# Start-up and tail rework: finer first weight steps, re-timed loads of x, shorter warm-up, and output stores spread over two queues

A Trainium2 kernel in Tile, reviewed for correctness before it was run.

## The reference

~~~python
import jax, jax.numpy as jnp
from jax import lax
import numpy as np
D_MODEL = 2048
BATCH = 1
SEQ = 256
DEPTH = 1
ATT_HEAD_DIM = 64
ATT_Q_HEADS = 16
ATT_KV_HEADS = 4
ATT_GROUP = ATT_Q_HEADS // ATT_KV_HEADS
WINDOW = 128
ATT_BLOCK = WINDOW
ATT_WIDTH = ATT_Q_HEADS * ATT_HEAD_DIM
KV_WIDTH = ATT_KV_HEADS * ATT_HEAD_DIM
POOL_WINDOWS = (2, 4, 8, 16)
POOL_GROUPS = len(POOL_WINDOWS)
POOL_WIDTH = D_MODEL // 2
POOL_GROUP_DIM = POOL_WIDTH // POOL_GROUPS
D_INNER = D_MODEL
SSM_HEAD_DIM = 64
SSM_HEADS = D_INNER // SSM_HEAD_DIM
SSM_GROUPS = 4
HEADS_PER_GROUP = SSM_HEADS // SSM_GROUPS
D_STATE = 128
CONV_K = 4
CHUNK = 128
CONV_CH = D_INNER + 2 * SSM_GROUPS * D_STATE
N_BRANCH = 3
D_FF = -(-8 * D_MODEL // (3 * 256)) * 256
EPS = 1e-6
IN_WIDTHS = (ATT_WIDTH, KV_WIDTH, KV_WIDTH, POOL_WIDTH, D_INNER, CONV_CH, SSM_HEADS, N_BRANCH * D_MODEL)
IN_COLS = sum(IN_WIDTHS)
kernel_name = 'hybrid_gated_swa_pool_ssd_block'
def split_points(widths):
    pts, acc = [], 0
    for w in widths[:-1]:
        acc += w
        pts.append(acc)
    return pts
def rmsnorm(x, w):
    xf = x.astype(jnp.float32)
    y = xf * lax.rsqrt(jnp.mean(xf * xf, axis=-1, keepdims=True) + EPS)
    return (y * w.astype(jnp.float32)).astype(x.dtype)
def sink_window_attention(q, k, v, sink):
    b, l = q.shape[0], q.shape[1]
    nb = l // ATT_BLOCK
    qb = q.reshape(b, nb, ATT_BLOCK, ATT_KV_HEADS, ATT_GROUP, ATT_HEAD_DIM)
    kb = k.reshape(b, nb, ATT_BLOCK, ATT_KV_HEADS, ATT_HEAD_DIM)
    vb = v.reshape(b, nb, ATT_BLOCK, ATT_KV_HEADS, ATT_HEAD_DIM)
    def with_prev(t):
        prev = jnp.pad(t[:, :-1], ((0, 0), (1, 0), (0, 0), (0, 0), (0, 0)))
        return jnp.concatenate([prev, t], axis=2)
    kk, vv = with_prev(kb), with_prev(vb)
    scores = jnp.einsum('bnqkgd,bnskd->bnkgqs', qb, kk).astype(jnp.float32) * (ATT_HEAD_DIM ** -0.5)
    blk = jnp.arange(nb)[:, None, None]
    qpos = blk * ATT_BLOCK + jnp.arange(ATT_BLOCK)[None, :, None]
    kpos = (blk - 1) * ATT_BLOCK + jnp.arange(2 * ATT_BLOCK)[None, None, :]
    diff = qpos - kpos
    mask = (diff >= 0) & (diff < WINDOW) & (kpos >= 0)
    scores = jnp.where(mask[None, :, None, None], scores, -jnp.inf)
    sink_l = sink.astype(jnp.float32).reshape(ATT_KV_HEADS, ATT_GROUP)[None, None, :, :, None, None]
    sink_l = jnp.broadcast_to(sink_l, scores.shape[:-1] + (1,))
    probs = jax.nn.softmax(jnp.concatenate([scores, sink_l], axis=-1), axis=-1)[..., :-1]
    out = jnp.einsum('bnkgqs,bnskd->bnqkgd', probs.astype(v.dtype), vv)
    return out.reshape(b, l, ATT_WIDTH)
def multiscale_pool(u, pool_w, pool_scale):
    b, l, _ = u.shape
    ug = u.reshape(b, l, POOL_GROUPS, POOL_GROUP_DIM).astype(jnp.float32)
    cs = jnp.cumsum(ug, axis=1)
    t = jnp.arange(l)
    means = []
    for gi, w in enumerate(POOL_WINDOWS):
        c = cs[:, :, gi]
        shifted = jnp.pad(c, ((0, 0), (w, 0), (0, 0)))[:, :l]
        cnt = jnp.minimum(t + 1, w).astype(jnp.float32)[None, :, None]
        means.append((c - shifted) / cnt)
    mixed = (jnp.stack(means, axis=2) - ug).astype(u.dtype)
    y = jnp.einsum('blgc,gcd->blgd', mixed, pool_w).reshape(b, l, POOL_WIDTH)
    return y * pool_scale
def ssd_mixer(z, xbc, dt_raw, conv_w, conv_b, dt_bias, a_log, d_skip, norm_w):
    b, l, _ = xbc.shape
    xbc = lax.conv_general_dilated(xbc, conv_w[:, None, :].astype(xbc.dtype), window_strides=(1,),
                                   padding=[(CONV_K - 1, 0)], dimension_numbers=('NWC', 'WIO', 'NWC'),
                                   feature_group_count=CONV_CH) + conv_b
    xbc = jax.nn.silu(xbc)
    nc = l // CHUNK
    xs = xbc[..., :D_INNER].astype(jnp.float32).reshape(b, nc, CHUNK, SSM_GROUPS, HEADS_PER_GROUP, SSM_HEAD_DIM)
    bm = xbc[..., D_INNER:D_INNER + SSM_GROUPS * D_STATE].astype(jnp.float32).reshape(b, nc, CHUNK, SSM_GROUPS, D_STATE)
    cm = xbc[..., D_INNER + SSM_GROUPS * D_STATE:].astype(jnp.float32).reshape(b, nc, CHUNK, SSM_GROUPS, D_STATE)
    dt = jax.nn.softplus(dt_raw.astype(jnp.float32) + dt_bias.astype(jnp.float32))
    dt = dt.reshape(b, nc, CHUNK, SSM_GROUPS, HEADS_PER_GROUP)
    a = -jnp.exp(a_log.astype(jnp.float32)).reshape(SSM_GROUPS, HEADS_PER_GROUP)
    a_cs = jnp.cumsum(dt * a, axis=2)
    xdt = xs * dt[..., None]
    seg = a_cs[:, :, :, None] - a_cs[:, :, None, :]
    causal = jnp.tril(jnp.ones((CHUNK, CHUNK), dtype=bool))
    decay = jnp.exp(jnp.where(causal[:, :, None, None], seg, -jnp.inf))
    cb = jnp.einsum('bclgn,bcsgn->bclsg', cm, bm)
    y_diag = jnp.einsum('bclsg,bclsge,bcsgep->bclgep', cb, decay, xdt)
    decay_to_end = jnp.exp(a_cs[:, :, -1:] - a_cs)
    states = jnp.einsum('bcsgn,bcsge,bcsgep->bcgepn', bm, decay_to_end, xdt)
    chunk_decay = jnp.exp(a_cs[:, :, -1])
    def step(h, inp):
        st, dec = inp
        return h * dec[..., None, None] + st, h
    h0 = jnp.zeros((b, SSM_GROUPS, HEADS_PER_GROUP, SSM_HEAD_DIM, D_STATE), jnp.float32)
    _, prev = lax.scan(step, h0, (jnp.moveaxis(states, 1, 0), jnp.moveaxis(chunk_decay, 1, 0)))
    prev = jnp.moveaxis(prev, 0, 1)
    y_off = jnp.einsum('bclgn,bcgepn,bclge->bclgep', cm, prev, jnp.exp(a_cs))
    y = y_diag + y_off + d_skip.astype(jnp.float32).reshape(SSM_GROUPS, HEADS_PER_GROUP)[:, :, None] * xs
    y = y.reshape(b, l, D_INNER)
    g = (y * jax.nn.silu(z.astype(jnp.float32))).reshape(b, l, SSM_GROUPS, D_INNER // SSM_GROUPS)
    g = g * lax.rsqrt(jnp.mean(g * g, axis=-1, keepdims=True) + EPS)
    return (g.reshape(b, l, D_INNER) * norm_w.astype(jnp.float32)).astype(z.dtype)
def setup_inputs(seed: int = 0) -> dict:
    key = jax.random.key(seed)
    ks = jax.random.split(key, 24)
    f32 = jnp.float32
    def nrm(k, shape, scale):
        return jax.random.normal(k, shape, f32) * scale
    dt0 = jnp.exp(jax.random.uniform(ks[6], (DEPTH, SSM_HEADS), f32, np.log(1e-3), np.log(1e-1)))
    dt_bias = dt0 + jnp.log(-jnp.expm1(-dt0))
    a_log = jnp.log(jax.random.uniform(ks[7], (DEPTH, SSM_HEADS), f32, 1.0, 16.0))
    return {
        'x': nrm(ks[0], (BATCH, SEQ, D_MODEL), 1.0),
        'ln1_w': 1.0 + nrm(ks[1], (DEPTH, D_MODEL), 0.05),
        'w_in': nrm(ks[2], (DEPTH, D_MODEL, IN_COLS), D_MODEL ** -0.5),
        'attn_sink': nrm(ks[3], (DEPTH, ATT_Q_HEADS), 0.5),
        'conv_w': nrm(ks[4], (DEPTH, CONV_K, CONV_CH), CONV_K ** -0.5),
        'conv_b': nrm(ks[5], (DEPTH, CONV_CH), 0.02),
        'dt_bias': dt_bias,
        'a_log': a_log,
        'd_skip': 1.0 + nrm(ks[8], (DEPTH, SSM_HEADS), 0.1),
        'ssm_norm_w': 1.0 + nrm(ks[9], (DEPTH, D_INNER), 0.05),
        'pool_w': nrm(ks[10], (DEPTH, POOL_GROUPS, POOL_GROUP_DIM, POOL_GROUP_DIM), POOL_GROUP_DIM ** -0.5),
        'pool_scale': 1.0 + nrm(ks[11], (DEPTH, POOL_WIDTH), 0.1),
        'w_attn_br': nrm(ks[12], (DEPTH, ATT_WIDTH, D_MODEL), ATT_WIDTH ** -0.5),
        'w_pool_br': nrm(ks[13], (DEPTH, POOL_WIDTH, D_MODEL), POOL_WIDTH ** -0.5),
        'w_ssm_br': nrm(ks[14], (DEPTH, D_INNER, D_MODEL), D_INNER ** -0.5),
        'w_out': nrm(ks[15], (DEPTH, D_MODEL, D_MODEL), D_MODEL ** -0.5),
        'ln2_w': 1.0 + nrm(ks[16], (DEPTH, D_MODEL), 0.05),
        'w_gate_up': nrm(ks[17], (DEPTH, D_MODEL, 2 * D_FF), D_MODEL ** -0.5),
        'w_down': nrm(ks[18], (DEPTH, D_FF, D_MODEL), D_FF ** -0.5),
        'final_w': 1.0 + nrm(ks[19], (D_MODEL,), 0.05),
    }
def reference(x, ln1_w, w_in, attn_sink, conv_w, conv_b, dt_bias, a_log, d_skip, ssm_norm_w,
              pool_w, pool_scale, w_attn_br, w_pool_br, w_ssm_br, w_out, ln2_w, w_gate_up,
              w_down, final_w):
    b, l, _ = x.shape
    pts = split_points(IN_WIDTHS)
    for i in range(DEPTH):
        h = rmsnorm(x, ln1_w[i])
        proj = h @ w_in[i]
        q, k, v, u, z, xbc, dt_raw, gate_logits = jnp.split(proj, pts, axis=-1)
        att = sink_window_attention(q.reshape(b, l, ATT_Q_HEADS, ATT_HEAD_DIM),
                                    k.reshape(b, l, ATT_KV_HEADS, ATT_HEAD_DIM),
                                    v.reshape(b, l, ATT_KV_HEADS, ATT_HEAD_DIM), attn_sink[i])
        pool = multiscale_pool(u, pool_w[i], pool_scale[i])
        ssm = ssd_mixer(z, xbc, dt_raw, conv_w[i], conv_b[i], dt_bias[i], a_log[i], d_skip[i], ssm_norm_w[i])
        gates = jax.nn.sigmoid(gate_logits.astype(jnp.float32)).astype(x.dtype).reshape(b, l, N_BRANCH, D_MODEL)
        merged = (gates[:, :, 0] * (att @ w_attn_br[i])
                  + gates[:, :, 1] * (pool @ w_pool_br[i])
                  + gates[:, :, 2] * (ssm @ w_ssm_br[i]))
        x = x + merged @ w_out[i]
        h2 = rmsnorm(x, ln2_w[i])
        gu = h2 @ w_gate_up[i]
        x = x + (jax.nn.silu(gu[..., :D_FF]) * gu[..., D_FF:]) @ w_down[i]
    return rmsnorm(x, final_w)
_drawn_inputs = setup_inputs
def setup_inputs(seed=0):
    import zlib
    import numpy as np
    out = dict(_drawn_inputs(seed))
    spreads = {}
    factors = {'attn_sink': 8.0, 'conv_b': 4.188}
    for name, (base, spread) in spreads.items():
        noise = np.random.default_rng([zlib.crc32(name.encode()), seed]).standard_normal(out[name].shape)
        drawn = base * np.exp(spread * noise) if base else spread * noise
        out[name] = __import__('jax').numpy.asarray(drawn.astype(out[name].dtype))
    for name, factor in factors.items():
        out[name] = (out[name] * factor).astype(out[name].dtype)
    return out
~~~

## The kernel before

This version passed the check below.

~~~python
from collections import deque
from contextlib import ExitStack
import numpy as np
import concourse.bass as bass
import concourse.tile as tile
from concourse import mybir
from concourse._compat import with_exitstack
F32 = mybir.dt.float32
F32R = mybir.dt.float32r
AF = mybir.ActivationFunctionType
ALU = mybir.AluOpType
AX = mybir.AxisListType
P = 128
D = 2048
SEQ = 256
T = SEQ // P
EPS = 1e-6
KD = D // P
HD = 64
KVH = 4
QG = 4
C_Q = 0
C_K = 1024
C_V = 1280
C_U = 1536
C_Z = 2560
C_XBC = 4608
C_DT = 7680
C_G = 7712
NB = 512
POOL_WINDOWS = (2, 4, 8, 16)
PADW = 16
SSM_HEADS = 32
GROUPS = 4
HPG = 8
DFF = 5632
FB = DFF // NB
SHARE = 1.4 / 1024
FF_PARTS = (range(0, 4), range(4, 8), range(8, FB))
NEG = -1e30
K_LE = 0
K_GT = 128
K_MC = 256
K_MP = 384
K_IV = 512
K_N = K_IV + 4 * PADW
def constants():
    c = np.zeros((P, K_N), np.float32)
    r = np.arange(P)
    c[:, K_LE:K_LE + P] = r[:, None] <= r[None, :]
    c[:, K_GT:K_GT + P] = r[:, None] > r[None, :]
    c[:, K_MC:K_MC + P] = np.where(r[None, :] > r[:, None], 0.0, NEG)
    c[:, K_MP:K_MP + P] = np.where(r[None, :] <= r[:, None], 0.0, NEG)
    for g, w in enumerate(POOL_WINDOWS):
        n = np.minimum(np.arange(PADW) + 1, w).astype(np.float32)
        c[:, K_IV + g * PADW:K_IV + (g + 1) * PADW] = np.float32(1.0) / n
    return np.concatenate([np.eye(P, dtype=np.float32), c], axis=1)
@with_exitstack
def hybrid_block(ctx: ExitStack, tc: tile.TileContext, ins, out):
    nc = tc.nc
    pe, dve, act, pool, sp = nc.tensor, nc.vector, nc.scalar, nc.gpsimd, nc.sync
    const = ctx.enter_context(tc.tile_pool(name="const", bufs=1))
    wpool = ctx.enter_context(tc.tile_pool(name="wpool", bufs=1))
    work = ctx.enter_context(tc.tile_pool(name="work", bufs=1))
    small = ctx.enter_context(tc.tile_pool(name="small", bufs=1))
    dram = ctx.enter_context(tc.tile_pool(name="dram", bufs=1, space=bass.MemoryType.DRAM))
    ps_acc = ctx.enter_context(tc.tile_pool(name="ps_acc", bufs=4, space=bass.MemoryType.PSUM))
    ps_tr = ctx.enter_context(tc.tile_pool(name="ps_tr", bufs=2, space=bass.MemoryType.PSUM))
    ps_sm = ctx.enter_context(tc.tile_pool(name="ps_sm", bufs=2, space=bass.MemoryType.PSUM))
    def k4(shape, dt=F32, name="k4"):
        return work.tile([P, *shape], dt, tag="k4", name=name, bufs=22)
    def k2(shape, dt=F32, name="k2", tag="k2", bufs=6):
        return work.tile([P, *shape], dt, tag=tag, name=name, bufs=bufs)
    def k1(shape, dt=F32, name="k1", tag="k1", bufs=6):
        return work.tile([P, *shape], dt, tag=tag, name=name, bufs=bufs)
    def tiny(shape, name, bufs=2):
        return small.tile([P, *shape], F32, tag=name, name=name, bufs=bufs)
    def acc():
        return ps_acc.tile([P, NB], F32, tag="acc", name="acc")
    def tr():
        return ps_tr.tile([P, NB], F32, tag="tr", name="tr")
    def sm():
        return ps_sm.tile([P, NB], F32, tag="sm", name="sm")
    def bc(ap, shape):
        while ap.ndim < len(shape):
            ap = ap.unsqueeze(ap.ndim)
        return ap.broadcast_to(shape)
    tasks = deque()
    spare = [0.0]
    def later(fn, cost=0.0):
        tasks.append((fn, cost))
    def pause(cost):
        tasks.append((lambda: None, cost))
    def side(share):
        spare[0] = min(spare[0] + share, 4.0)
        if tasks and spare[0] > 0:
            fn, cost = tasks.popleft()
            spare[0] -= cost
            fn()
    def finish_tasks():
        while tasks:
            tasks.popleft()[0]()
        spare[0] = 0.0
    def split(src, hi, lo, scale=None):
        if scale is None:
            act.copy(hi, src)
            dve.tensor_tensor(lo, src, hi.bitcast(F32), ALU.subtract)
        else:
            act.activation(hi, src, AF.Copy, scale=scale)
            dve.scalar_tensor_tensor(lo, src, scale, hi.bitcast(F32), ALU.mult, ALU.subtract)
    def weights(loads, shape):
        raw = wpool.tile([P, *shape], F32, tag="raw", name="raw", bufs=4)
        for to, src in loads:
            sp.dma_start(to(raw), src)
        n, cols = shape
        parts = []
        for h in range(2):
            a, b = h * (n // 2), (h + 1) * (n // 2)
            hi = wpool.tile([P, b - a, cols], F32R, tag="whi", name="whi", bufs=5)
            lo = wpool.tile([P, b - a, cols], F32R, tag="wlo", name="wlo", bufs=5)
            split(raw[:, a:b], hi, lo)
            parts.append((a, b, hi, lo))
        return parts
    def rows(w, k0, n, c0, cols):
        return w[k0 * P:(k0 + n) * P, c0:c0 + cols].rearrange("(k p) c -> p k c", p=P)
    class Parts:
        def __init__(self, n, name):
            self.t = [
                (k4([4, SEQ], F32R, f"{name}_hi"), k4([4, SEQ], F32R, f"{name}_lo")) for _ in range(n // 4)
            ]
        def hi(self, k):
            return self.t[k // 4][0][:, k % 4, :]
        def lo(self, k):
            return self.t[k // 4][1][:, k % 4, :]
        def two(self, k):
            hi, lo = self.t[k // 4]
            return hi[:, k % 4:k % 4 + 2, :], lo[:, k % 4:k % 4 + 2, :]
    def three(o, xh, xl, yh, yl, first, last):
        pe.matmul(o, lhsT=xh, rhs=yh, start=first, stop=False)
        pe.matmul(o, lhsT=xh, rhs=yl, start=False, stop=False)
        pe.matmul(o, lhsT=xl, rhs=yh, start=False, stop=last)
    def tokens_block(a, nk, loads_of, cols, loaded=None):
        accs = [acc() for _ in range(T)]
        step = 8 if cols <= 256 else 4
        for i in range(0, nk, step):
            n = min(step, nk - i)
            pieces = weights(loads_of(i, n), [n, cols])
            if loaded is not None:
                loaded(i)
            for s, e, hi, lo in pieces:
                for t in range(T):
                    tok = slice(t * P, (t + 1) * P)
                    for j in range(e - s):
                        k = i + s + j
                        three(
                            accs[t][:, :cols], a.hi(k)[:, tok], a.lo(k)[:, tok], hi[:, j, :], lo[:, j, :],
                            k == 0, k == nk - 1,
                        )
                side((e - s) * cols * SHARE)
        return accs
    def plain_loads(w, k0, c0, cols):
        return lambda i, n: [(lambda r: r[:, :, :], rows(w, k0 + i, n, c0, cols))]
    def channels_block(a, loads_of):
        accs = [acc() for _ in range(2)]
        for i in range(0, KD, 8):
            for s, e, hi, lo in weights(loads_of(i), [8, 256]):
                for j in range(e - s):
                    k = i + s + j
                    for c in range(2):
                        wh, wl = hi[:, j, c * P:(c + 1) * P], lo[:, j, c * P:(c + 1) * P]
                        three(accs[c][:, :SEQ], wh, wl, a.hi(k), a.lo(k), k == 0, k == KD - 1)
                side((e - s) * 256 * SHARE)
        return accs
    def plain_loads_c(w, c0):
        return lambda i: [(lambda r: r[:, :, :], rows(w, i, 8, c0, 256))]
    w_in = ins["w_in"][0]
    x_in = ins["x"][0].rearrange("(t p) c -> p t c", p=P)
    ones = const.tile([P, P], F32, name="ones")
    pool.memset(ones, 1.0)
    def keep_warm(n):
        p = sm()
        for _ in range(n):
            pe.matmul(p[:, :P], lhsT=ones, rhs=ones, start=True, stop=True)
    keep_warm(9)
    ident = const.tile([P, P], F32, name="ident")
    cst = const.tile([P, K_N], F32, name="cst")
    xs4 = [k4([T, NB], F32, "x") for _ in range(4)]
    vec = k2([2, P], F32, name="vec")
    r0 = 0
    VEC = {}
    for name, n in (("ln2_w", 16), ("ssm_norm_w", 16), ("pool_scale", 8), ("conv_b", 24)):
        VEC[name] = r0, n
        r0 += n
    n_vec = r0
    def vec_load(name):
        a, n = VEC[name]
        pool.dma_start(vec[a:a + n, 0, :], ins[name][0].rearrange("(a c) -> a c", c=P))
    act.dma_start(ident, ins["cst"][:, :P])
    ln1 = k2([P], F32, "ln1")
    sp.dma_start(ln1[:KD, :], ins["ln1_w"][0].rearrange("(a c) -> a c", c=P))
    sp.dma_start(xs4[0], x_in[:, :, 0:NB])
    act.activation(tiny([1], "junk1"), ones[:, :1], AF.Square)
    vecs = const.tile([P, n_vec + 96], F32, name="vecs")
    vt = sm()
    ln1c = const.tile([P, KD], F32, name="ln1c")
    pe.transpose(vt[:, :KD], ln1[:KD, :], ident[:KD, :KD])
    dve.tensor_copy(ln1c, vt[:, :KD])
    def vcol(name, i):
        return vecs[:, VEC[name][0] + i:VEC[name][0] + i + 1]
    def convw(tap, i):
        c = n_vec + tap * 24 + i
        return vecs[:, c:c + 1]
    def rsqrt(ss, n, shape, name, more=EPS):
        v = tiny(shape, f"{name}_v", 1)
        r = tiny(shape, f"{name}_r", 1)
        q = tiny(shape, f"{name}_q", 1)
        dve.tensor_scalar(v, ss, 1.0 / n, more, ALU.mult, ALU.add)
        act.activation(r, v, AF.Sqrt)
        dve.reciprocal(r, r)
        dve.scalar_tensor_tensor(q, r, -0.5, r, ALU.mult, ALU.mult)
        dve.tensor_tensor(q, q, v, ALU.mult)
        dve.scalar_tensor_tensor(r, q, 1.5, r, ALU.add, ALU.mult)
        return r
    def transposed(block, k0, dst, scale=None):
        for kk in range(0, 4, 2):
            p = tr().rearrange("p (k s) -> p k s", k=2)
            for k in range(2):
                for t in range(T):
                    pe.transpose(
                        p[:, k, t * P:(t + 1) * P], block[:, t, (kk + k) * P:(kk + k + 1) * P], ident
                    )
            if scale is None:
                hi, lo = dst.two(k0 + kk)
                split(p, hi, lo)
            else:
                for k in range(2):
                    kt = k0 + kk + k
                    split(p[:, k, :], dst.hi(kt), dst.lo(kt), scale(kt))
    def turn(block, k0, dst, scale=None):
        tt = k4([4, SEQ], F32, "tt")
        src = block.rearrange("p t (k j c) -> p t k j c", k=4, j=4)
        to = tt.rearrange("p k (t i s) -> p t k i s", t=T, i=4)
        def squares(rows_):
            for i in rows_:
                for j in range(4):
                    dve.transpose(to[32 * j:32 * j + 32, :, :, i, :], src[32 * i:32 * i + 32, :, :, j, :])
        def parts():
            if scale is None:
                hi, lo = dst.t[k0 // 4]
                split(tt, hi, lo)
            else:
                for k in range(4):
                    split(tt[:, k, :], dst.hi(k0 + k), dst.lo(k0 + k), scale(k0 + k))
        later(lambda: squares((0, 1)), 2.0)
        later(lambda: squares((2, 3)), 2.0)
        later(parts, 1.2)
    h = Parts(KD, "h")
    ss1 = tiny([T, 4], "ss1", 1)
    def h_chunk(j):
        transposed(xs4[j], 4 * j, h, lambda k: ln1c[:, k:k + 1])
    def x_squares(j):
        for t in range(T):
            junk = k2([NB], F32, "junk")
            if t:
                act.activation(junk, xs4[j][:, t, :], AF.Square, accum_out=ss1[:, t, j:j + 1])
            else:
                dve.scalar_tensor_tensor(
                    junk, xs4[j][:, t, :], 1.0, xs4[j][:, t, :], ALU.mult, ALU.mult, accum_out=ss1[:, t, j:j + 1]
                )
    le = cst[:, K_LE:K_LE + P]
    heads = const.tile([P, 3, SSM_HEADS], F32, name="heads")
    sink = const.tile([P, 16], F32, name="sink")
    nsink = const.tile([P, 16], F32, name="nsink")
    upto = const.tile([P, T, SSM_HEADS], F32, name="upto")
    upto_rows = dram.tile([T, SSM_HEADS, P], F32, name="upto_rows")
    rst = const.tile([P, SEQ], F32, name="rst")
    for name in ("ln2_w", "ssm_norm_w", "pool_scale", "conv_b"):
        vec_load(name)
    pool.dma_start(vec[:96, 1, :], ins["conv_w"][0].rearrange("k (a c) -> (k a) c", c=P))
    for i, name in enumerate(("dt_bias", "a_log", "d_skip")):
        pool.dma_start(heads[:, i, :], ins[name][0].partition_broadcast(P))
    pool.dma_start(sink, ins["attn_sink"][0].partition_broadcast(P))
    pool.dma_start(cst, ins["cst"][:, P:])
    def vdt_loads(i, n):
        return [
            (lambda r: r[:, :, 0:256], rows(w_in, i, n, C_V, 256)),
            (lambda r: r[:, :, 256:288], rows(w_in, i, n, C_DT, 32)),
        ]
    def x_next(i):
        for j in {0: (1,), 4: (2, 3)}.get(i, ()):
            sp.dma_start(xs4[j], x_in[:, :, j * NB:(j + 1) * NB])
    h_chunk(0)
    keep_warm(4)
    for j in range(1, 4):
        later(lambda j=j: h_chunk(j))
        later(lambda j=j: x_squares(j - 1))
    vdt = tokens_block(h, KD, vdt_loads, 288, x_next)
    x_squares(3)
    ssum1 = tiny([T], "ssum1", 1)
    dve.tensor_reduce(ssum1, ss1, AX.X, ALU.add)
    rstd1 = rsqrt(ssum1, D, [T], "rs1")
    diag = k2([T, P], F32, "diag")
    for t in range(T):
        dve.tensor_scalar(diag[:, t, :], ident, rstd1[:, t:t + 1], None, ALU.mult)
    rp = sm()
    pe.matmul(rp[:, :SEQ], lhsT=ones, rhs=diag.rearrange("p a b -> p (a b)"), start=True, stop=True)
    dve.tensor_copy(rst, rp[:, :SEQ])
    v = work.tile([P, T, 256], F32, tag="v", name="v", bufs=1)
    dt_in = tiny([T, SSM_HEADS], "dt_in", 1)
    for t, a in enumerate(vdt):
        act.mul(v[:, t, :], a[:, 0:256], rstd1[:, t:t + 1])
        dve.scalar_tensor_tensor(
            dt_in[:, t, :], a[:, 256:288], rstd1[:, t:t + 1], heads[:, 0, :], ALU.mult, ALU.add
        )
    hs = [T, SSM_HEADS]
    dt = tiny(hs, "dt", 1)
    dta = tiny(hs, "dta", 1)
    dec = tiny([2, SSM_HEADS], "dec", 1)
    def times():
        e_ = tiny(hs, "sp_e", 1)
        s_ = tiny(hs, "sp_s", 1)
        s2 = tiny(hs, "sp_s2", 1)
        pl = tiny(hs, "sp_p", 1)
        dve.scalar_tensor_tensor(e_, dt_in, -1.0, dt_in, ALU.mult, ALU.min)
        first = act.activation(e_, e_, AF.Exp)
        with tc.issue_after(first.ins):
            ea = const.tile([P, SSM_HEADS], F32, name="ea")
            act.activation(ea, heads[:, 1, :], AF.Exp)
        dve.tensor_scalar(s_, e_, 2.0, None, ALU.add)
        dve.reciprocal(s_, s_)
        dve.tensor_tensor(s_, s_, e_, ALU.mult)
        dve.tensor_tensor(s2, s_, s_, ALU.mult)
        top = 19
        dve.tensor_scalar(pl, s2, 2.0 / top, 2.0 / (top - 2), ALU.mult, ALU.add)
        for m in range(top - 4, 0, -2):
            dve.tensor_tensor(pl, pl, s2, ALU.mult)
            dve.tensor_scalar(pl, pl, 2.0 / m, None, ALU.add)
        dve.tensor_tensor(pl, pl, s_, ALU.mult)
        done = dve.scalar_tensor_tensor(dt, dt_in, 0.0, pl, ALU.max, ALU.add)
        dve.scalar_tensor_tensor(dta, dt, -1.0, ea.unsqueeze(1).broadcast_to([P, *hs]), ALU.mult, ALU.mult)
        with tc.issue_after(done.ins):
            dve.tensor_scalar(nsink, sink, -1.0, None, ALU.mult)
    def times_sums():
        cs = sm()
        pe.matmul(cs[:, :SSM_HEADS], lhsT=le, rhs=dta[:, 1, :], start=True, stop=True)
        pe.matmul(
            cs[:, SSM_HEADS:2 * SSM_HEADS], lhsT=cst[:, K_GT:K_GT + P], rhs=dta[:, 0, :], start=True, stop=True
        )
        act.activation(dec.rearrange("p a b -> p (a b)"), cs[:, :2 * SSM_HEADS], AF.Exp)
        by_token, by_head = sm(), sm()
        for c in range(T):
            pe.matmul(
                by_token[:, c * SSM_HEADS:(c + 1) * SSM_HEADS], lhsT=le, rhs=dta[:, c, :], start=True, stop=True
            )
            pe.matmul(by_head[:SSM_HEADS, c * P:(c + 1) * P], lhsT=dta[:, c, :], rhs=le, start=True, stop=True)
        act.copy(upto.rearrange("p a b -> p (a b)"), by_token[:, :T * SSM_HEADS])
        rows_ = k1([T, P], F32, "rows", "cv", 4)
        act.copy(rows_[:SSM_HEADS].rearrange("p a b -> p (a b)"), by_head[:SSM_HEADS, :T * P])
        pool.dma_start(upto_rows.rearrange("c h l -> h c l"), rows_[:SSM_HEADS])
    def vec_turn():
        vt2 = sm()
        pe.transpose(vt2[:, :n_vec], vec[:n_vec, 0, :], ident[:n_vec, :n_vec])
        pe.transpose(vt2[:, P:P + 96], vec[:96, 1, :], ident[:96, :96])
        dve.tensor_copy(vecs[:, :n_vec], vt2[:, :n_vec])
        dve.tensor_copy(vecs[:, n_vec:], vt2[:, P:P + 96])
    later(times, 4.0)
    later(vec_turn, 0.3)
    pause(9.0)
    later(times_sums)
    kT = [k1([SEQ], F32, "kT", "tk", 16) for _ in range(KVH)]
    qT = [k1([SEQ], F32, "qT", "tk", 16) for _ in range(8)]
    for c, a in enumerate(channels_block(h, plain_loads_c(w_in, C_K))):
        for n in range(2):
            half = slice(n * HD, (n + 1) * HD)
            for to in range(2):
                dve.tensor_tensor(
                    kT[2 * c + n][to * HD:(to + 1) * HD, :], a[half, :SEQ], rst[half, :], ALU.mult
                )
    for b in range(4):
        for c, a in enumerate(channels_block(h, plain_loads_c(w_in, C_Q + 256 * b))):
            dve.scalar_tensor_tensor(qT[2 * b + c], a[:, :SEQ], HD ** -0.5, rst, ALU.mult, ALU.mult)
    att = Parts(8, "att")
    att_s, att_p = {}, {}
    def att_scores(j):
        for n in range(T):
            nk = n + 1
            keys = slice(0, SEQ) if n else slice(0, P)
            w = nk * P
            S = k4([QG, w], F32, "S")
            att_s[j, n] = S
            mask = cst[:, K_MC:K_MC + SEQ] if n else cst[:, K_MP:K_MP + P]
            Sv = S.rearrange("p (i two) k -> p two i k", two=2)
            for par in range(2):
                half = slice(par * HD, (par + 1) * HD)
                p = tr()
                for i in range(2):
                    pe.matmul(
                        p[:, i * w:(i + 1) * w],
                        lhsT=qT[2 * j + i][half, n * P:(n + 1) * P],
                        rhs=kT[j][half, keys],
                        start=True,
                        stop=True,
                    )
                dve.tensor_tensor(
                    Sv[:, par],
                    p[:, :2 * w].rearrange("p (h k) -> p h k", h=2),
                    mask.unsqueeze(1).broadcast_to([P, 2, w]),
                    ALU.add,
                )
            nm = tiny([QG], "nm")
            den = tiny([QG], "den")
            es = tiny([QG], "es")
            dve.tensor_reduce(nm, S, AX.X, ALU.max, negate=True)
            dve.tensor_tensor(nm, nm, nsink[:, 4 * j:4 * j + 4], ALU.min)
            dve.tensor_tensor(es, sink[:, 4 * j:4 * j + 4], nm, ALU.add)
            for i in range(QG):
                act.activation(
                    S[:, i, :], S[:, i, :], AF.Exp, bias=nm[:, i:i + 1], accum_out=den[:, i:i + 1]
                )
            act.activation(es, es, AF.Exp)
            dve.tensor_tensor(den, den, es, ALU.add)
            dve.reciprocal(den, den)
            dve.tensor_tensor(S, S, bc(den, [P, QG, w]), ALU.mult)
    def att_turn(j, n):
        for s in range(n + 1):
            p = tr()
            for i in range(QG):
                pe.transpose(p[:, i * P:(i + 1) * P], att_s[j, n][:, i, s * P:(s + 1) * P], ident)
            pt = k2([QG, P], F32, "pt")
            (act.copy if s else dve.tensor_copy)(pt.rearrange("p a b -> p (a b)"), p)
            att_p[j, n, s] = pt.rearrange("p (i two) q -> p two i q", two=2)
    def att_values(j):
        o = sm()
        ov = o.rearrange("p (i s) -> p i s", i=2)
        for n in range(T):
            for par in range(2):
                for s in range(n + 1):
                    pe.matmul(
                        ov[par * HD:(par + 1) * HD, :, n * P:(n + 1) * P],
                        lhsT=v[:, s, j * HD:(j + 1) * HD],
                        rhs=att_p[j, n, s][:, par],
                        start=s == 0,
                        stop=s == n,
                    )
        hi, lo = att.two(2 * j)
        split(ov, hi, lo)
    later(lambda: att_scores(0), 6.5)
    for j in range(KVH):
        if j + 1 < KVH:
            later(lambda j=j: att_scores(j + 1), 6.5)
        later(lambda j=j: (att_turn(j, 0), att_turn(j, 1)), 1.2)
        later(lambda j=j: att_values(j), 0.6)
    done = [0]
    def note():
        done[0] = 1
    later(note)
    def conv(a, ci, dst):
        x = k1([SEQ], F32, "cx", "cv", 4)
        c = k1([SEQ], F32, "cv", "cv", 4)
        dve.tensor_tensor(x, a[:, :SEQ], rst, ALU.mult)
        act.activation(c, x, AF.Identity, scale=convw(3, ci), bias=vcol("conv_b", ci))
        for tap in (2, 1, 0):
            d = 3 - tap
            dve.scalar_tensor_tensor(
                c[:, d:], x[:, :SEQ - d], convw(tap, ci), c[:, d:], ALU.mult, ALU.add
            )
        act.activation(dst, c, AF.Silu)
    BT, CT = [], []
    for b in range(4):
        for c, a in enumerate(channels_block(h, plain_loads_c(w_in, C_XBC + D + 256 * b))):
            d = k1([SEQ], F32, "bcT", "tk", 16)
            conv(a, 16 + 2 * b + c, d)
            (BT if b < 2 else CT).append(d)
    mix = {}
    def mix_rows(g):
        for c in range(T):
            mt = mix[c, g] = k4([HPG, P], F32, "mt")
            pool.dma_start(
                mt.rearrange("p a b -> p (a b)"),
                upto_rows[c, g * HPG:(g + 1) * HPG, :].rearrange("h l -> (h l)").partition_broadcast(P),
            )
    def mix_decays(c, g):
        mt = mix[c, g]
        for i in range(HPG):
            k = g * HPG + i
            act.activation(mt[:, i, :], mt[:, i, :], AF.Relu, scale=-1.0, bias=upto[:, c, k:k + 1])
        act.activation(mt, mt, AF.Exp, scale=-1.0)
    def mix_product(c, g):
        tok = slice(c * P, (c + 1) * P)
        p = sm()
        pe.matmul(p[:, :P], lhsT=BT[g][:, tok], rhs=CT[g][:, tok], start=True, stop=True)
        cb = k1([P], F32, "cb", "cb", 2)
        dve.tensor_tensor(cb, p[:, :P], le, ALU.mult)
        mt = mix[c, g]
        dve.tensor_tensor(mt, mt, cb.unsqueeze(1).broadcast_to([P, HPG, P]), ALU.mult)
    bnat = k2([GROUPS, P], F32, "bnat", "bnat", 1)
    def b_turn():
        p = tr()
        for g in range(GROUPS):
            pe.transpose(p[:, g * P:(g + 1) * P], BT[g][:, :P], ident)
        act.copy(bnat.rearrange("p a b -> p (a b)"), p)
    ys = []
    hv = [P, HPG, HD]
    xdts, sts = {}, {}
    def heads_of(ap):
        return ap.rearrange("p (h d) -> p h d", h=HPG)
    def ssd_turn(g, xT, rows_):
        src = xT.rearrange("p k (c j t) -> p c k j t", c=T, j=4)
        to = ys[g].rearrange("p c (k i s) -> p c k i s", k=4, i=4)
        for i in rows_:
            for j in range(4):
                dve.transpose(to[32 * j:32 * j + 32, :, :, i, :], src[32 * i:32 * i + 32, :, :, j, :])
    def ssd_x(c, g):
        yv = heads_of(ys[g][:, c, :])
        xdt = xdts[c, g] = k2([HPG, HD], F32, "xdt")
        dve.tensor_tensor(xdt, yv, bc(dt[:, c, g * HPG:(g + 1) * HPG], hv), ALU.mult)
        pool.tensor_tensor(yv, yv, bc(heads[:, 2, g * HPG:(g + 1) * HPG], hv), ALU.mult)
    def ssd_diag(c, g):
        p = sm()
        xdt, mt = xdts[c, g], mix[c, g]
        for i in range(HPG):
            pe.matmul(p[:, i * HD:(i + 1) * HD], lhsT=mt[:, i, :], rhs=xdt[:, i, :], start=True, stop=True)
        dve.tensor_tensor(ys[g][:, c, :], p, ys[g][:, c, :], ALU.add)
        if c == 0:
            dve.tensor_tensor(xdt, xdt, bc(dec[:, 1, g * HPG:(g + 1) * HPG], hv), ALU.mult)
    def ssd_state(g):
        p = sm()
        pe.matmul(p, lhsT=bnat[:, g, :], rhs=xdts[0, g].rearrange("p a b -> p (a b)"), start=True, stop=True)
        st = sts[g] = k2([NB], F32, "st")
        act.copy(st, p)
    def ssd_off(g):
        p = sm()
        pe.matmul(p, lhsT=CT[g][:, P:], rhs=sts[g], start=True, stop=True)
        off = k2([HPG, HD], F32, "off")
        dve.tensor_tensor(off, heads_of(p), bc(dec[:, 0, g * HPG:(g + 1) * HPG], hv), ALU.mult)
        yv = heads_of(ys[g][:, 1, :])
        pool.tensor_tensor(yv, yv, off, ALU.add)
    later(b_turn)
    for g in range(GROUPS):
        xT = k4([4, SEQ], F32, "xT")
        for b in range(2):
            for c, a in enumerate(channels_block(h, plain_loads_c(w_in, C_XBC + 512 * g + 256 * b))):
                conv(a, 4 * g + 2 * b + c, xT[:, 2 * b + c, :])
            spare[0] -= 3.4
        def start(g=g, xT=xT):
            ys.append(k4([T, NB], F32, "y"))
            ssd_turn(g, xT, (0, 1))
        later(lambda g=g: mix_rows(g))
        later(start, 2.7)
        later(lambda g=g: mix_decays(0, g))
        later(lambda g=g, xT=xT: ssd_turn(g, xT, (2, 3)), 2.7)
        later(lambda g=g: mix_product(0, g), 1.4)
        later(lambda g=g: (mix_decays(1, g), ssd_x(0, g)), 0.6)
        later(lambda g=g: (mix_product(1, g), ssd_x(1, g)), 2.0)
        later(lambda g=g: ssd_diag(0, g), 1.2)
        later(lambda g=g: (ssd_diag(1, g), ssd_state(g)), 0.6)
        later(lambda g=g: ssd_off(g), 0.6)
    m4 = []
    def gate(br, j):
        sg = k4([T, NB], F32, "sg")
        for t, a in enumerate(tokens_block(h, KD, plain_loads(w_in, 0, C_G + br * D + j * NB, NB), NB)):
            act.activation(sg[:, t, :], a, AF.Sigmoid, scale=rstd1[:, t:t + 1])
        return sg
    def branch(br, j, a_parts, w, sg):
        if br == 0:
            m4.append(k4([T, NB], F32, "m"))
        nk = w.shape[0] // P
        for t, a in enumerate(tokens_block(a_parts, nk, plain_loads(w, 0, j * NB, NB), NB)):
            if br == 0:
                dve.tensor_tensor(m4[j][:, t, :], a, sg[:, t, :], ALU.mult)
            else:
                dve.tensor_tensor(sg[:, t, :], a, sg[:, t, :], ALU.mult)
                (dve if j == 3 else pool).tensor_tensor(m4[j][:, t, :], m4[j][:, t, :], sg[:, t, :], ALU.add)
    for j in range(4):
        sg = gate(0, j)
        while not done[0]:
            tasks.popleft()[0]()
        branch(0, j, att, ins["w_attn_br"][0], sg)
    finish_tasks()
    po = Parts(8, "po")
    def pool_mix(pair):
        pw = ins["pool_w"][0].rearrange("g (c p) d -> p (g c) d", p=P)
        g0 = pair[0][0]
        w2 = weights([(lambda r: r[:, :, :], pw[:, 2 * g0:2 * g0 + 4])], [4, 256])
        for (g, mhi, mlo), (_, _, wh, wl) in zip(pair, w2):
            p = sm().rearrange("p (k s) -> p k s", k=2)
            for d in range(2):
                cols = slice(d * P, (d + 1) * P)
                for c in range(2):
                    three(p[:, d, :], wh[:, c, cols], wl[:, c, cols], mhi[:, c, :], mlo[:, c, :], c == 0, c == 1)
            for d in range(2):
                k = 2 * g + d
                split(p[:, d, :], po.hi(k), po.lo(k), vcol("pool_scale", k))
    pair = []
    for g, win in enumerate(POOL_WINDOWS):
        U = k4([2, PADW + SEQ], F32, "U")
        pool.memset(U[:, :, :PADW], 0.0)
        for c, a in enumerate(channels_block(h, plain_loads_c(w_in, C_U + 256 * g))):
            dve.tensor_tensor(U[:, c, PADW:], a[:, :SEQ], rst, ALU.mult)
        src, sh = U, 1
        while sh < win:
            s = k4([2, PADW + SEQ], F32, "Us")
            lo_ = 2 * sh - 1
            pool.tensor_tensor(s[:, :, lo_:], src[:, :, lo_:], src[:, :, lo_ - sh:PADW + SEQ - sh], ALU.add)
            src, sh = s, 2 * sh
        mx = k2([2, SEQ], F32, "mx")
        sv = src[:, :, PADW:]
        dve.scalar_tensor_tensor(mx, sv, 1.0 / win, U[:, :, PADW:], ALU.mult, ALU.subtract)
        fx = tiny([2, PADW], "fx")
        iv = cst[:, K_IV + g * PADW:K_IV + (g + 1) * PADW].unsqueeze(1).broadcast_to([P, 2, PADW])
        dve.tensor_tensor(fx, sv[:, :, :PADW], iv, ALU.mult)
        dve.tensor_tensor(mx[:, :, :PADW], fx, U[:, :, PADW:2 * PADW], ALU.subtract)
        hi, lo = k2([2, SEQ], F32R, "mx_hi"), k2([2, SEQ], F32R, "mx_lo")
        split(mx, hi, lo)
        pair.append((g, hi, lo))
        if g % 2:
            pause(9.0)
            later(lambda pair=pair: pool_mix(pair), 2.4)
            pair = []
    sg_pool = [gate(1, 0)]
    finish_tasks()
    for j in range(4):
        if j:
            sg_pool.append(gate(1, j))
        branch(1, j, po, ins["w_pool_br"][0], sg_pool[j])
    ssg = tiny([T, GROUPS], "ssg", 1)
    ssm = Parts(KD, "ssm")
    for g in range(GROUPS):
        for t, a in enumerate(tokens_block(h, KD, plain_loads(w_in, 0, C_Z + g * NB, NB), NB)):
            sz = k2([NB], F32, "sz")
            act.activation(sz, a, AF.Silu, scale=rstd1[:, t:t + 1])
            dve.tensor_tensor(ys[g][:, t, :], ys[g][:, t, :], sz, ALU.mult)
            junk = k2([NB], F32, "junk")
            act.activation(junk, ys[g][:, t, :], AF.Square, accum_out=ssg[:, t, g:g + 1])
        def finish(g=g):
            rstd = rsqrt(ssg[:, :, g], NB, [T], "rsg")
            for t in range(T):
                dve.tensor_scalar(ys[g][:, t, :], ys[g][:, t, :], rstd[:, t:t + 1], None, ALU.mult)
        later(finish, 1.5)
        turn(ys[g], 4 * g, ssm, lambda k: vcol("ssm_norm_w", k))
    sg_ssm = [gate(2, j) for j in range(2)]
    finish_tasks()
    for j in range(4):
        branch(2, j, ssm, ins["w_ssm_br"][0], sg_ssm[j])
        if j + 2 < 4:
            sg_ssm.append(gate(2, j + 2))
        if j == 1:
            mp = Parts(KD, "mp")
            for i in range(2):
                turn(m4[i], 4 * i, mp)
        elif j > 1:
            turn(m4[j], 4 * j, mp)
    x2 = []
    for j in range(4):
        xj = k4([T, NB], F32, "x2")
        sp.dma_start(xj, x_in[:, :, j * NB:(j + 1) * NB])
        x2.append(xj)
    ss2 = tiny([T, 4], "ss2", 1)
    x2p = Parts(KD, "x2p")
    for j in range(4):
        for t, a in enumerate(tokens_block(mp, KD, plain_loads(ins["w_out"][0], 0, j * NB, NB), NB)):
            dve.tensor_tensor(x2[j][:, t, :], a, x2[j][:, t, :], ALU.add)
            junk = k2([NB], F32, "junk")
            act.activation(junk, x2[j][:, t, :], AF.Square, accum_out=ss2[:, t, j:j + 1])
        turn(x2[j], 4 * j, x2p, lambda k: vcol("ln2_w", k))
    ssum2 = tiny([T], "ssum2", 1)
    dve.tensor_reduce(ssum2, ss2, AX.X, ALU.add)
    rstd2 = rsqrt(ssum2, D, [T], "rs2")
    wgu, wd = ins["w_gate_up"][0], ins["w_down"][0]
    fw = [k1([256], F32, "fw", "tk", 16) for _ in range(8)]
    for i, f_ in enumerate(fw):
        sp.dma_start(f_, ins["final_w"][i * 256:(i + 1) * 256].partition_broadcast(P))
    ss3 = tiny([T, 4], "ss3", 1)
    def down(j, c0, cols, i, accs):
        for t, a in enumerate(accs):
            x_ = x2[j][:, t, c0:c0 + cols]
            dve.tensor_tensor(x_, a[:, :cols], x_, ALU.add)
            if i is not None:
                junk = k2([cols], F32, "junk")
                act.activation(junk, x_, AF.Square, accum_out=ss3[:, t, i:i + 1])
                for c in range(c0, c0 + cols, 256):
                    dve.tensor_tensor(
                        x2[j][:, t, c:c + 256], x2[j][:, t, c:c + 256], fw[(j * NB + c) // 256], ALU.mult
                    )
    for some in FF_PARTS:
        f = Parts(4 * len(some), "f")
        for i, b in enumerate(some):
            a_ = k4([T, NB], F32, "ff")
            for t, a in enumerate(tokens_block(x2p, KD, plain_loads(wgu, 0, b * NB, NB), NB)):
                act.activation(a_[:, t, :], a, AF.Silu, scale=rstd2[:, t:t + 1])
            if b == FB - 1:
                act.activation(tiny([1], "junk1"), a_[:, 1, :1], AF.Square)
                act.activation(tiny([1], "junk1"), rstd2[:, :1], AF.Sqrt)
            for t, a in enumerate(tokens_block(x2p, KD, plain_loads(wgu, 0, DFF + b * NB, NB), NB)):
                dve.scalar_tensor_tensor(
                    a_[:, t, :], a, rstd2[:, t:t + 1], a_[:, t, :], ALU.mult, ALU.mult
                )
            turn(a_, 4 * i, f)
        k0, nk = 4 * some[0], 4 * len(some)
        last = some[-1] == FB - 1
        for j in range(3 if last else 4):
            down(j, 0, NB, j if last else None, tokens_block(f, nk, plain_loads(wd, k0, j * NB, NB), NB))
    down(3, 0, 256, 3, tokens_block(f, nk, plain_loads(wd, k0, 3 * NB, 256), 256))
    wl = []
    for i in range(0, nk, 8):
        n = min(8, nk - i)
        raw = wpool.tile([P, n, 256], F32, tag="raw", name="raw", bufs=4)
        sp.dma_start(raw, rows(wd, k0 + i, n, 3 * NB + 256, 256))
        for b in range(0, n, 4):
            hi, lo = k4([4, 256], F32R, "wl_hi"), k4([4, 256], F32R, "wl_lo")
            split(raw[:, b:b + 4], hi, lo)
            wl.append((hi, lo))
    part = tiny([T], "part", 1)
    dve.tensor_reduce(part, ss3, AX.X, ALU.add)
    dve.tensor_scalar(part, part, 1.0 / D, EPS, ALU.mult, ALU.add)
    out_v = out[0].rearrange("(t p) c -> p t c", p=P)
    for t in range(T):
        tok = slice(t * P, (t + 1) * P)
        o = acc()[:, :256]
        for k in range(nk):
            hi, lo = wl[k // 4]
            three(o, f.hi(k)[:, tok], f.lo(k)[:, tok], hi[:, k % 4, :], lo[:, k % 4, :], k == 0, k == nk - 1)
        x_ = x2[3][:, t, 256:]
        dve.tensor_tensor(x_, o, x_, ALU.add)
        junk = k2([256], F32, "junk")
        ss = tiny([1], "ss_last")
        dve.scalar_tensor_tensor(junk, x_, 1.0, x_, ALU.mult, ALU.mult, accum_out=ss)
        rstd = rsqrt(ss, D, [1], "rs3", part[:, t:t + 1])
        for j in range(4):
            if j == 3:
                dve.scalar_tensor_tensor(x_, x_, rstd, fw[7], ALU.mult, ALU.mult)
                act.mul(x2[j][:, t, :256], x2[j][:, t, :256], rstd)
            elif j == 1:
                act.mul(x2[j][:, t, :], x2[j][:, t, :], rstd)
            else:
                dve.tensor_scalar(x2[j][:, t, :], x2[j][:, t, :], rstd, None, ALU.mult)
            sp.dma_start(out_v[:, t, j * NB:(j + 1) * NB], x2[j][:, t, :])
_INS = [
    "x", "ln1_w", "w_in", "attn_sink", "conv_w", "conv_b", "dt_bias", "a_log", "d_skip", "ssm_norm_w",
    "pool_w", "pool_scale", "w_attn_br", "w_pool_br", "w_ssm_br", "w_out", "ln2_w", "w_gate_up", "w_down",
    "final_w",
]
def kernel(**inputs):
    import concourse.bacc as bacc
    from concourse.bass_utils import run_bass_kernel_spmd
    nc = bacc.Bacc("TRN2", target_bir_lowering=False, num_devices=1)
    arrays, aps = {}, {}
    given = {name: np.ascontiguousarray(inputs[name]) for name in _INS}
    given["cst"] = constants()
    for name, a in given.items():
        arrays[f"in_{name}_dram"] = a
        aps[name] = nc.dram_tensor(f"in_{name}_dram", a.shape, mybir.dt.from_np(a.dtype), kind="ExternalInput").ap()
    out = nc.dram_tensor("out_0_dram", (1, SEQ, D), F32, kind="ExternalOutput").ap()
    with tile.TileContext(nc) as tc:
        hybrid_block(tc, aps, out)
    r = run_bass_kernel_spmd(nc, [arrays], core_ids=[0])
    return r.results[0]["out_0_dram"]
~~~

## The change

The change aims to shorten the head and tail of the kernel. At the head, the first quarter of x is split over the SP and ACT queues, the first two weight loads cover two k-rows instead of four, and the remaining quarters of x are issued later so that they do not delay the first weights. The sums of squares of x move out of the side-task queue to after the first projection, with empty tasks keeping the pacing. At the tail, the last quarter is scaled and stored first, and the stores are shared between SP and ACT.

~~~diff
--- before.py
+++ after.py
@@ -138,13 +138,12 @@
     def three(o, xh, xl, yh, yl, first, last):
         pe.matmul(o, lhsT=xh, rhs=yh, start=first, stop=False)
         pe.matmul(o, lhsT=xh, rhs=yl, start=False, stop=False)
         pe.matmul(o, lhsT=xl, rhs=yh, start=False, stop=last)
-    def tokens_block(a, nk, loads_of, cols, loaded=None):
+    def tokens_block(a, nk, loads_of, cols, loaded=None, steps=None):
         accs = [acc() for _ in range(T)]
         step = 8 if cols <= 256 else 4
-        for i in range(0, nk, step):
-            n = min(step, nk - i)
+        for i, n in steps or [(i, min(step, nk - i)) for i in range(0, nk, step)]:
             pieces = weights(loads_of(i, n), [n, cols])
             if loaded is not None:
                 loaded(i)
             for s, e, hi, lo in pieces:
@@ -180,9 +179,9 @@
     def keep_warm(n):
         p = sm()
         for _ in range(n):
             pe.matmul(p[:, :P], lhsT=ones, rhs=ones, start=True, stop=True)
-    keep_warm(9)
+    keep_warm(7)
     ident = const.tile([P, P], F32, name="ident")
     cst = const.tile([P, K_N], F32, name="cst")
     xs4 = [k4([T, NB], F32, "x") for _ in range(4)]
     vec = k2([2, P], F32, name="vec")
@@ -194,12 +193,13 @@
     n_vec = r0
     def vec_load(name):
         a, n = VEC[name]
         pool.dma_start(vec[a:a + n, 0, :], ins[name][0].rearrange("(a c) -> a c", c=P))
+    ln1 = k2([P], F32, "ln1")
+    sp.dma_start(xs4[0][:, :, :256], x_in[:, :, 0:256])
     act.dma_start(ident, ins["cst"][:, :P])
-    ln1 = k2([P], F32, "ln1")
-    sp.dma_start(ln1[:KD, :], ins["ln1_w"][0].rearrange("(a c) -> a c", c=P))
-    sp.dma_start(xs4[0], x_in[:, :, 0:NB])
+    act.dma_start(ln1[:KD, :], ins["ln1_w"][0].rearrange("(a c) -> a c", c=P))
+    act.dma_start(xs4[0][:, :, 256:], x_in[:, :, 256:NB])
     act.activation(tiny([1], "junk1"), ones[:, :1], AF.Square)
     vecs = const.tile([P, n_vec + 96], F32, name="vecs")
     vt = sm()
     ln1c = const.tile([P, KD], F32, name="ln1c")
@@ -286,17 +286,18 @@
             (lambda r: r[:, :, 0:256], rows(w_in, i, n, C_V, 256)),
             (lambda r: r[:, :, 256:288], rows(w_in, i, n, C_DT, 32)),
         ]
     def x_next(i):
-        for j in {0: (1,), 4: (2, 3)}.get(i, ()):
+        for j in {2: (1,), 4: (2,), 8: (3,)}.get(i, ()):
             sp.dma_start(xs4[j], x_in[:, :, j * NB:(j + 1) * NB])
     h_chunk(0)
-    keep_warm(4)
+    keep_warm(2)
     for j in range(1, 4):
         later(lambda j=j: h_chunk(j))
-        later(lambda j=j: x_squares(j - 1))
-    vdt = tokens_block(h, KD, vdt_loads, 288, x_next)
-    x_squares(3)
+        later(lambda: None)
+    vdt = tokens_block(h, KD, vdt_loads, 288, x_next, [(0, 2), (2, 2), (4, 4), (8, 4), (12, 4)])
+    for j in range(4):
+        x_squares(j)
     ssum1 = tiny([T], "ssum1", 1)
     dve.tensor_reduce(ssum1, ss1, AX.X, ALU.add)
     rstd1 = rsqrt(ssum1, D, [T], "rs1")
     diag = k2([T, P], F32, "diag")
@@ -725,17 +726,19 @@
         junk = k2([256], F32, "junk")
         ss = tiny([1], "ss_last")
         dve.scalar_tensor_tensor(junk, x_, 1.0, x_, ALU.mult, ALU.mult, accum_out=ss)
         rstd = rsqrt(ss, D, [1], "rs3", part[:, t:t + 1])
-        for j in range(4):
-            if j == 3:
-                dve.scalar_tensor_tensor(x_, x_, rstd, fw[7], ALU.mult, ALU.mult)
-                act.mul(x2[j][:, t, :256], x2[j][:, t, :256], rstd)
-            elif j == 1:
+        dve.scalar_tensor_tensor(x_, x_, rstd, fw[7], ALU.mult, ALU.mult)
+        sp.dma_start(out_v[:, t, 3 * NB + 256:], x_)
+        act.mul(x2[3][:, t, :256], x2[3][:, t, :256], rstd)
+        act.dma_start(out_v[:, t, 3 * NB:3 * NB + 256], x2[3][:, t, :256])
+        for j in range(3):
+            if j == 1:
                 act.mul(x2[j][:, t, :], x2[j][:, t, :], rstd)
+                act.dma_start(out_v[:, t, j * NB:(j + 1) * NB], x2[j][:, t, :])
             else:
                 dve.tensor_scalar(x2[j][:, t, :], x2[j][:, t, :], rstd, None, ALU.mult)
-            sp.dma_start(out_v[:, t, j * NB:(j + 1) * NB], x2[j][:, t, :])
+                sp.dma_start(out_v[:, t, j * NB:(j + 1) * NB], x2[j][:, t, :])
 _INS = [
     "x", "ln1_w", "w_in", "attn_sink", "conv_w", "conv_b", "dt_bias", "a_log", "d_skip", "ssm_norm_w",
     "pool_w", "pool_scale", "w_attn_br", "w_pool_br", "w_ssm_br", "w_out", "ln2_w", "w_gate_up", "w_down",
     "final_w",
~~~

## The check

The check is the build for the chip, then a run in the instruction-level simulator with its race detector on. The run must end, and the outputs must be finite and agree with the reference within bounds. The ways it can end:

A. it passes
B. a data race: two accesses to the same memory (SBUF, PSUM or DRAM) that nothing orders, a PSUM bank conflict among them
C. a semaphore race: a wait that different increments can meet, or an increment or clear that is not ordered with a wait and can change what the wait sees
D. deadlock or hang: instructions wait on each other for ever, whether the build finds the cycle, the simulator stops, or the run times out
E. NaN or inf turns up in an output or on the way
F. wrong values: finite, but they differ from the reference by more than the check allows
G. a read of memory that was never written or still holds another tile's data, or an access out of bounds
H. the build refuses the kernel: no space, an operand or instruction that the hardware rules do not allow, or a check of the builder such as low-precision accumulation
I. the chip stops the program with an error

## The review, before the run

**Loads of x against the side tasks (highest risk).** `xs4[1..3]` are written only by `x_next`, called as `loaded(i)` once per weight step. They are read by `h_chunk(j)`, which is queued with `later` and run by `side(...)` once per piece. Dependencies are recorded in the order the code issues instructions, so each load must be issued before its reader.

The new steps are `[(0, 2), (2, 2), (4, 4), (8, 4), (12, 4)]`. `weights` cuts every step into two pieces, so the first two steps give one-row pieces. Their `side` share is 1·288·1.4/1024 = 0.394. `spare` starts at 0.0 and these tasks cost 0.0, so every `side` call pops one task. The queue is h_chunk(1), empty, h_chunk(2), empty, h_chunk(3), empty.

- Step (0,2): `loaded(0)` finds no key 0 in `{2: (1,), 4: (2,), 8: (3,)}` and loads nothing. After k=0, `side` pops h_chunk(1), which transposes `xs4[1]`. No instruction has written that tile.
- Step (2,2): `loaded(2)` now issues the load of `xs4[1]`, too late. After k=2, `side` pops h_chunk(2), which reads `xs4[2]`, also unwritten.
- Step (4,4): `loaded(4)` issues the load of `xs4[2]`. After k=4 and 5, h_chunk(3) reads `xs4[3]`, whose load waits for `loaded(8)`.

All three chunks are read one step before their load is issued. The framework can order the later DMA only behind the read (write after read). It cannot make the read wait for a write that it has not yet seen.

The old version was safe: `{0: (1,), 4: (2, 3)}` issued each load before the pieces of the step that popped its reader. The finer steps doubled the number of `side` calls over k=0..3, while the loads of `xs4[1]` and `xs4[3]` moved later.

The tile has no slot and no data at that read, since slots come with the first write. Either the tools refuse the read as one of unwritten memory, or the transposes read NaN fill, which reaches `h` and every projection. No path gives right values.

**Order of `h` itself.** h_chunk(1) is issued before k=4, h_chunk(2) before k=8 and h_chunk(3) before k=12, so `h` is issued in time. Only its source is missing.

**First quarter of x.** SP writes `xs4[0][:, :, :256]` and ACT writes the other half. Both precede `h_chunk(0)` in the code and together cover the tile. `ln1` is loaded before its transpose.

**Accumulation.** The steps cover k=0..15 once. `k == 0` starts and `k == nk - 1` stops each group. The two token accumulators sit in separate banks, so the clearing rule in the Trainium skill's "PSUM — Partial Sum Buffer" is respected.

**Weight slots.** Raw tiles of [2,288] and split tiles of [1,288] fit their tags. Each step still takes one raw slot of four and two hi/lo slots of five, freed by matmuls that are issued at once.

**Squares.** `x_squares(0..3)` run after `tokens_block`, when all four loads have been issued, and fill all of `ss1` before the reduce. The `k4` tag holds 4 x tiles and 8 `h` tiles, 12 of 22.

**Warm-up.** `keep_warm(7)` and `keep_warm(2)` write PSUM that nobody reads.

**Tail.** `x_` is scaled by `rstd` and `fw[7]`, then stored by SP. The first half of `x2[3]` got its `fw` factor in `down`, is scaled on ACT and stored by ACT. Quarters 0 to 2 are each scaled before their store. The output ranges are disjoint and complete, and the tracked dependencies order each store.

**Least trust:** the table in `x_next` beside the per-piece `side` calls. Giving the loads keys 0, 2 and 4 would put each one ahead of its reader.

The main doubt is the label: a refused unwritten read is most likely, then NaN found by the simulator, then a builder complaint about a tile without a slot.

A 3%, B 1%, C 1%, D 5%, E 12%, F 2%, G 65%, H 10%, I 1%.

Forecast: G.

## The result

The version produced NaN or inf.

~~~text
NonfiniteError: tr_172 has 32768 nan elements, 100%
~~~

## The repair

A later version passed the same check. Against the failing version:

~~~diff
--- before.py
+++ after.py
@@ -289,12 +289,11 @@
     def x_next(i):
         for j in {2: (1,), 4: (2,), 8: (3,)}.get(i, ()):
             sp.dma_start(xs4[j], x_in[:, :, j * NB:(j + 1) * NB])
+            later(lambda j=j: h_chunk(j))
     h_chunk(0)
     keep_warm(2)
-    for j in range(1, 4):
-        later(lambda j=j: h_chunk(j))
-        later(lambda: None)
-    vdt = tokens_block(h, KD, vdt_loads, 288, x_next, [(0, 2), (2, 2), (4, 4), (8, 4), (12, 4)])
+    with tc.manual_schedule(engines={sp.engine}):
+        vdt = tokens_block(h, KD, vdt_loads, 288, x_next, [(0, 2), (2, 2), (4, 4), (8, 4), (12, 4)])
     for j in range(4):
         x_squares(j)
     ssum1 = tiny([T], "ssum1", 1)
~~~

## Why

**The fault.** The loads of `xs4[1..3]` are issued by `for j in {2: (1,), 4: (2,), 8: (3,)}.get(i, ())`. Their readers, `later(lambda j=j: h_chunk(j))`, were already in the task queue before `tokens_block` began. Nothing in the code ties a queued chunk to its load. The number of `side` calls decides which comes first.

The queue held h_chunk(1), empty, h_chunk(2), empty, h_chunk(3), empty, each at cost 0.0. `spare` is positive from the first call, so each `side` call pops one task. `weights` cuts each step in two, so the steps `(0, 2), (2, 2), (4, 4)` give these events:

- `loaded(0)` issues no load. After k=0, h_chunk(1) reads `xs4[1]`. After k=1 the empty task is popped.
- `loaded(2)` issues the load of `xs4[1]`. After k=2, h_chunk(2) reads `xs4[2]`. After k=3 the empty task is popped.
- `loaded(4)` issues the load of `xs4[2]`. After k=4 and 5, h_chunk(3) reads `xs4[3]`, whose load waits for `loaded(8)`.

Each read is therefore traced before its load. Dependencies follow the order in which instructions are traced, so the load can only be held behind the read.

The version before issued the load of `xs4[1]` at step 0 and those of `xs4[2]` and `xs4[3]` at step 4. Its `side` calls came after two k-rows each, so h_chunk(1) was popped after k=1, h_chunk(2) after k=5 and h_chunk(3) after k=9. Each load came first.

**The message.** The simulator fills never-written memory with NaN. `transposed` moves it through `pe.transpose` into a `tr` tile. Then `split(p[:, k, :], dst.hi(kt), dst.lo(kt), scale(kt))` reads 128 × 256 = 32768 elements, the count reported. "100%" fits a source unwritten in both token halves.

A `tr` tile is also read at 256 columns in `att_scores` for n = 0. That lies far downstream of `h`, after the reads of the `vdt` accumulators, which would already hold NaN.

**The repair.** `later(lambda j=j: h_chunk(j))` now stands directly after `sp.dma_start(xs4[j], ...)` in `x_next`, and the loop that queued the chunks in advance is gone. A chunk cannot be popped before its load has been issued. The timing still suits `h`: h_chunk(1) is popped after k=2, h_chunk(2) after k=5 and h_chunk(3) after k=9, ahead of the use of rows 4, 8 and 12. This cures the fault, because the read now has a write before it to wait for.

Removing `later(lambda: None)` only drops spacing that is no longer needed. `with tc.manual_schedule(engines={sp.engine}):` names only the SP engine. The Python inside it runs in the same order, so the order in which reads and loads are traced comes from the moved `later`; nothing shown says what else this context does.

**Not settled.** The repair was run as a whole, so whether it passes without `manual_schedule` is not run. The message does not say which of the three chunks owned `tr_172`. Keeping the queue and using load keys 0, 2 and 4 would also put each load first by the same count; that is not run.

## On a chip

It would do harm on a chip as well: the code gives the transposes no load to wait for, so rows 4 to 15 of `h` would be built from whatever SBUF held, most likely wrong numbers with no error. This rests on the code's order of issue; nothing shown says what those bytes would be.

## The review in hindsight

The review named the cause but chose another letter: G at 65%, E at 12%. Its deciding step was the walk through `side` pops against the keys of `x_next`, with each chunk found one step ahead of its load. That trace agrees with the repair.

The choice of letter went wrong at "Either the tools refuse the read as one of unwritten memory, or the transposes read NaN fill". The first branch was preferred after "The tile has no slot and no data at that read". Here the transposes read the NaN fill of memory never written, and the simulator reported it at a `tr` tile.

The review had the count for those slots in hand: "12 of 22" for the `k4` tag. With 12 tiles in 22 slots, no `k4` slot had held an earlier tile at that point, so the read by `pe.transpose` meets plain NaN fill, which here surfaces downstream at a `tr` tile as a non-finite value.

## What to carry to other kernels

When readers sit in a side queue and their loads are issued by a callback in the loop, list both in one sequence, pop by pop, whenever the step size or the load table changes. Halving a step doubles the `side` calls over the same rows and can move a reader ahead of its load; queueing the reader directly after its load removes the dependence of that pair on the count, but the pop must still be checked to come before the use of what the reader writes. To predict the symptom, name the instruction that reads: in this simulator a `pe.transpose` from a slot that no earlier tile has used yields NaN, which may be reported at a later tile.
